# A change to a kernel

A Trainium2 kernel in Tile for eight cores. Each change is traced through the code before it is run; then its result is given, and at the end why.

## The inputs

From the reference program:

~~~python
D_MODEL = 1024
BATCH = 1
SEQ = 512
DEPTH = 1
CHUNK = 64
Q_BLOCK = 128
MEM_LEN = 256
HEAD_DIM = 64
BR_W = 512
N_BRANCH = 4
A_HEADS = BR_W // (2 * HEAD_DIM)
F_HEADS = BR_W // HEAD_DIM
CONV_W = BR_W
CONV_K = 31
SC_W = BR_W
SC_K = 3
IN_COLS = 3 * BR_W + (3 * BR_W + F_HEADS) + 2 * CONV_W + 3 * SC_W
X_HEADS = 4
X_HEAD_DIM = 128
X_W = X_HEADS * X_HEAD_DIM
D_FF = 2816
FFN_K = 3
EPS = 1e-6
kernel_name = "hybrid_parallel_gated_streaming_encoder"
_drawn_inputs = setup_float32
def setup_float32(seed: int = 0) -> dict:
    key = jax.random.key(0)
    ks = iter(jax.random.split(key, 48))
    L, D = DEPTH, D_MODEL
    def nrm(shape, scale):
        return jax.random.normal(next(ks), shape, jnp.float32) * scale
    def gain(shape):
        return 1.0 + nrm(shape, 0.05)
    return {
        "x": nrm((BATCH, SEQ, D), 1.0),
        "mem": nrm((BATCH, MEM_LEN, D), 1.0),
        "norm_mix_pre": gain((L, D)),
        "norm_mix_post": gain((L, D)),
        "w_in": nrm((L, D, IN_COLS), D ** -0.5),
        "b_fgt": 2.0 + nrm((L, F_HEADS), 0.1),
        "lam_q1": nrm((L, HEAD_DIM), 0.1),
        "lam_k1": nrm((L, HEAD_DIM), 0.1),
        "lam_q2": nrm((L, HEAD_DIM), 0.1),
        "lam_k2": nrm((L, HEAD_DIM), 0.1),
        "diff_norm": gain((L, 2 * HEAD_DIM)),
        "b_glu": nrm((L, 2 * CONV_W), 0.02),
        "conv_dw": nrm((L, CONV_K, CONV_W), CONV_K ** -0.5),
        "conv_dw_b": nrm((L, CONV_W), 0.02),
        "conv_ln_g": gain((L, CONV_W)),
        "conv_ln_b": nrm((L, CONV_W), 0.02),
        "sc_w": nrm((L, SC_K, SC_W), SC_K ** -0.5),
        "w_branch": nrm((L, N_BRANCH, BR_W, D), BR_W ** -0.5),
        "w_gate": nrm((L, D, N_BRANCH * D), D ** -0.5),
        "b_gate": nrm((L, N_BRANCH * D), 0.02),
        "w_out": nrm((L, D, D), D ** -0.5),
        "norm_x_pre": gain((L, D)),
        "norm_x_post": gain((L, D)),
        "norm_mem": gain((L, D)),
        "w_xq": nrm((L, D, X_W), D ** -0.5),
        "w_xkv": nrm((L, D, 2 * X_W), D ** -0.5),
        "w_xo": nrm((L, X_W, D), X_W ** -0.5),
        "norm_ffn_pre": gain((L, D)),
        "norm_ffn_post": gain((L, D)),
        "w_up": nrm((L, D, 2 * D_FF), D ** -0.5),
        "ffn_dw": nrm((L, FFN_K, 2 * D_FF), FFN_K ** -0.5),
        "ffn_dw_b": nrm((L, 2 * D_FF), 0.02),
        "w_down": nrm((L, D_FF, D), D_FF ** -0.5),
    }
def setup_float32(seed=0):
    import zlib
    import numpy as np
    out = dict(_drawn_inputs(seed))
    spreads = {}
    factors = {'b_fgt': 40.664,
     'lam_q1': 200.0,
     'lam_k2': 200.0,
     'b_glu': 7.569,
     'conv_dw_b': 4.499,
     'conv_ln_g': 2.99,
     'conv_ln_b': 8.0,
     'b_gate': 8.0,
     'ffn_dw_b': 4.171,
     'diff_norm': 3.879,
     'lam_k1': 8.0}
    for name, (base, spread) in spreads.items():
        noise = np.random.default_rng([zlib.crc32(name.encode()), seed]).standard_normal(out[name].shape)
        drawn = base * np.exp(spread * noise) if base else spread * noise
        out[name] = __import__('jax').numpy.asarray(drawn.astype(out[name].dtype))
    for name, factor in factors.items():
        out[name] = (out[name] * factor).astype(out[name].dtype)
    return out
def setup_inputs():
    return {k: jnp.asarray(v).astype(jnp.bfloat16) for k, v in setup_float32(0).items()}
~~~

## The kernel

This version passes the check below. Parts that the changes do not touch are left out, as marked.

~~~python
from concourse import mybir
import concourse.bass as bass
BF = mybir.dt.bfloat16
F32 = mybir.dt.float32
A = mybir.AluOpType
ACTF = mybir.ActivationFunctionType
AX = mybir.AxisListType
G = [list(range(8))]
EPS = 1e-6
SH = ("core_a", "core_b", "hbm")
def input_shard_spec():
    return {
# ... lines 13 to 21 left out
def kernel(tc, ins, outs):
    nc = tc.nc
    V, S, P, T, SY = nc.vector, nc.scalar, nc.gpsimd, nc.tensor, nc.sync
    out = outs[0]
    x, mem = ins["x"][0], ins["mem"][0]
    w_in, w_gate, w_up = ins["w_in"][0], ins["w_gate"][0], ins["w_up"][0]
# ... lines 28 to 33 left out
    def after(i, j):
        tc.add_manual_dep(i.ins, j.ins.name, dep_sync, reason="pace")
    def order(i, j):
        tc.add_manual_dep(i.ins, j.ins.name, dep_order, reason="order")
# ... lines 38 to 46 left out
                self.last = i
                return i
            return call
    V, S, T = Pinned(nc.vector), Pinned(nc.scalar), Pinned(nc.tensor)
    from contextlib import ExitStack
    with ExitStack() as es:
        C = es.enter_context(tc.sbuf_pool(name="c", bufs=1))
# ... lines 54 to 61 stand in the diff
            return PM.tile(list(shape), dt, tag="mm", name="mm")
        def sc_(shape=(128, 512), dt=F32):
            return PA.tile(list(shape), dt, tag="sc", name="sc")
        def tp(shape=(128, 1024), dt=BF):
            return PT.tile(list(shape), dt, tag="tp", name="tp")
        def sm(shape=(128, 512), dt=F32):
            return PS.tile(list(shape), dt, tag="sm", name="sm")
        warm = C.tile([128, 512], BF, name="warm")
        V.memset(warm[:], 0.0)
        ident = C.tile([128, 128], BF, name="ident")
        P.memset(ident[:], 1.0)
        P.affine_select(out=ident[:], in_=ident[:], pattern=[[-1, 128]], compare_op=A.is_equal, fill=0.0, base=0, channel_multiplier=1)
        epsc = C.tile([128, 1], F32, name="epsc")
        V.memset(epsc[:], EPS)
        prow = C.tile([64, 128], BF, name="prow")
        V.memset(prow[:], 0.0)
# ... lines 78 to 80 left out
        csall = K.tile([128, 8, 2, 256], BF, name="csall")
# ... lines 82 to 86 left out
        finall = K.tile([128, 8, 512], BF, name="finall")
        cc = es.enter_context(tc.collective(
            replica_groups=G, sems=10,
            shared_outs=[stall[:], csall[:], afall[:], xkvall[:], mixT[:], hfall[:], rsb[:], finall[:]]))
        def send(sem, dst, src, acq, **kw):
            inc = cc.remote_dma_broadcast_einops(dst, src, remote_sem=cc.sems[sem], **kw)
            t = cc.last_trigger
# ... lines 94 to 99 stand in the diff
        w_in_r = w_in.rearrange("(k p) c -> p k c", p=128)
        base = (spid // 4) * 1536 + (spid % 4) * 128
        def load_qkv(i):
            SY.dma_start(out=wqkv[:, :, i * 128:(i + 1) * 128], in_=w_in_r[:, :, bass.ds(base + i * 512, 128)])
        load_qkv(2)
        SY.dma_start(out=wqkv[:, :, 384:386], in_=w_in_r[:, :, bass.ds((spid % 4) * 2 + 3072, 2)])
        load_qkv(0)
        load_qkv(1)
        bft = C.tile([128, 2], BF, name="bft")
        SY.dma_start(out=bft[:], in_=ins["b_fgt"][:, bass.ds((spid % 4) * 2, 2)].to_broadcast([128, 2]))
        crow = C.tile([48, 64], BF, name="crow")
        SY.dma_start(out=crow[32:34, :], in_=ins["b_glu"][0].rearrange("(u c) -> u c", u=2)[:, bass.ds(spid * 64, 64)])
        wcs = W.tile([128, 8, 5, 64], BF, name="wcs")
        def load_cs(i):
            SY.dma_start(out=wcs[:, :, i, :], in_=w_in_r[:, :, bass.ds(spid * 64 + (3080 + i * 512), 64)])
        load_cs(0)
        load_cs(1)
        SY.dma_start(out=prow[32:36, :], in_=ins["b_gate"][0].rearrange("(n c) -> n c", n=4)[:, bass.ds(spid * 128, 128)])
        for i in range(2, 5):
            load_cs(i)
        wg = W.tile([128, 8, 4, 128], BF, name="wg", tag="w2")
        wg_r = w_gate.rearrange("(k p) c -> p k c", p=128)
        pace = []
        for n in range(4):
            pace.append(SY.dma_start(out=wg[:, :, n, :], in_=wg_r[:, :, bass.ds(spid * 128 + n * 1024, 128)]))
# ... lines 125 to 127 left out
        pace.append(SY.dma_start(out=wxkv[:], in_=ins["w_xkv"][0].rearrange("(k p) c -> p k c", p=128)))
        wbr = ins["w_branch"][0]
# ... lines 130 to 135 left out
        bup = ins["ffn_dw"][0]
        bub = ins["ffn_dw_b"][0]
        for gv in range(2):
            for kt in range(3):
                w = 128 if kt < 2 else 96
                SY.dma_start(out=prow2[gv * 9 + kt * 3: gv * 9 + kt * 3 + 3, 0:w],
# ... lines 142 to 149 stand in the diff
        P.affine_select(out=mask2[:, 1, :], in_=mask2[:, 1, :], pattern=[[-1, 128]], compare_op=A.is_ge, fill=-1e30, base=0, channel_multiplier=1)
        vm2 = C.tile([128, 2, 2, 128], BF, name="vm2")
        P.memset(vm2[:], 1.0)
        P.memset(vm2[:, 1, 0, 64:128], 0.0)
        P.memset(vm2[:, 1, 1, 0:64], 0.0)
        ftab = C.tile([128, 2], F32, name="ftab")
        P.memset(ftab[:, 0:1], 0.0)
        P.memset(ftab[:, 1:2], 1.0)
        tri = C.tile([128, 512], F16, name="tri")
        P.memset(tri[:], 1.0)
        P.affine_select(out=tri[:, 0:128], in_=tri[:, 0:128], pattern=[[1, 128]], compare_op=A.is_ge, fill=0.0, base=0, channel_multiplier=-1)
        mhalf = C.tile([128, 4], F32, name="mhalf")
        P.memset(mhalf[:], -0.5)
        onef = C.tile([1, 128], F32, name="onef")
        P.memset(onef[:], 1.0)
        ones1k = C.tile([128, 128], F32, name="ones1k")
        P.memset(ones1k[:], 1.0 / 1024)
        P.dma_start(out=crow[0:31, :], in_=ins["conv_dw"][0])
        P.dma_start(out=crow[31:32, :], in_=ins["conv_dw_b"][:])
        P.dma_start(out=crow[34:35, :], in_=ins["conv_ln_g"][:])
        P.dma_start(out=crow[35:36, :], in_=ins["conv_ln_b"][:])
        P.dma_start(out=crow[36:39, :], in_=ins["sc_w"][0])
        lamt = C.tile([1, 4, 64], BF, name="lamt")
        for i, n in enumerate(("lam_q1", "lam_k1", "lam_q2", "lam_k2")):
            P.dma_start(out=lamt[:, i, :], in_=ins[n][:])
        P.dma_start(out=prow[36:37, :], in_=ins["diff_norm"][:])
        P.dma_start(out=prow[8:16, :], in_=ins["norm_mem"][0].rearrange("(k p) -> k p", p=128))
        P.dma_start(out=prow[16:24, :], in_=ins["norm_x_pre"][0].rearrange("(k p) -> k p", p=128))
        P.dma_start(out=prow[24:32, :], in_=ins["norm_ffn_pre"][0].rearrange("(k p) -> k p", p=128))
        identf = C.tile([128, 128], F32, name="identf")
        V.tensor_copy(identf[:], ident[:])
        pairs = C.tile([128, 64], F32, name="pairs")
        V.tensor_tensor(pairs[:], identf[:, 0:64], identf[:, 64:128], A.add)
        pair = C.tile([128, 2, 64], F32, name="pair")
        V.tensor_scalar(pair[:], pairs[:].unsqueeze(1).to_broadcast([128, 2, 64]), 1.0 / 1024, None, A.mult)
        s16 = C.tile([128, 16], F32, name="s16")
        V.tensor_reduce(s16[:], identf[:].rearrange("p (r j) -> p j r", j=16), AX.X, A.add)
# ... lines 187 to 190 left out
        pw = mm()
# ... lines 192 to 195 left out
        hT = W.tile([128, 8, 512], BF, name="hT", tag="w4")
        xn = K.tile([128, 4, 1024], BF, name="xn", tag="b1")
        qT = K.tile([128, 512], BF, name="qT")
        kT = K.tile([128, 512], BF, name="kT")
# ... lines 200 to 202 left out
        gmix = C.tile([128, 8], F32, name="gmix")
        def rstd(dst, src, **kw):
            S.activation(dst, src, ACTF.Ln, bias=epsc[:], **kw)
            return S.activation(dst, dst, ACTF.Exp, scale=-0.5)
        def tt(t):
            return slice(t * 128, (t + 1) * 128)
        def square(t):
            sqj = R.tile([128, 1024], BF, name="sqj", tag="st%d" % (t % 2))
            if t % 2 == 0:
                S.activation(sqj[:], xs[:, t, :], ACTF.Square, accum_out=ss[:, t:t + 1])
            else:
                V.tensor_tensor_reduce(sqj[:], xs[:, t, :], xs[:, t, :], 1.0, 0.0, A.mult, A.add, ss[:, t:t + 1])
        def scale(t):
            rstd(rs[:, t:t + 1], ss[:, t:t + 1], scale=1.0 / 1024)
        def xnorm(t):
# ... lines 218 to 236 stand in the diff
            V.tensor_copy(fg[:, 2 * b:2 * b + 2, :], pvs[b][:, :, 128:130])
        def vevict(b):
            V.tensor_tensor(v0[:, 2 * b:2 * b + 2, :], pvs[b][:, :, 0:128], vm[:, 0:1, :].to_broadcast([128, 2, 128]), A.mult)
            V.tensor_tensor(v1[:, 2 * b:2 * b + 2, :], pvs[b][:, :, 0:128], vm[:, 1:2, :].to_broadcast([128, 2, 128]), A.mult)
        pqk = [sc_(), sc_()]
        def qk(i, t0, t1):
            cols = slice(t0 * 128, t1 * 128)
            for k in range(8):
                T.matmul(pqk[i][:, cols], lhsT=wqkv[:, k, i * 128:(i + 1) * 128], rhs=hT[:, k, cols], start=(k == 0), stop=(k == 7),
                         skip_group_check=True)
        square(0)
        square(1)
        scale(0)
# ... lines 250 to 293 stand in the diff
        V.scalar_tensor_tensor(fa[:], f1[:], -1.0, f1[:], A.mult, A.max)
        fe = C.tile([128, 4, 2], F32, name="fe")
        S.activation(fe[:], fa[:], ACTF.Exp, scale=-1.0)
        fl = C.tile([128, 4, 2], F32, name="fl")
        lnop = S.activation(fl[:], fe[:], ACTF.Ln, bias=1.0)
        V.tensor_scalar(f1[:], f1[:], 0.0, None, A.min)
# ... lines 300 to 333 stand in the diff
            for c in range(2):
# ... lines 335 to 342 stand in the diff
                V.tensor_tensor_reduce(st[:, 0:L], sct[i][c][:, 0:L], cb[:, c, 0:L], -0.125, 3e38, A.add, A.min, nmx[:, c:c + 1])
                S.activation(pe[:, c, 0:L], st[:, 0:L], ACTF.Exp, bias=nmx[:, c:c + 1], scale=-1.0, accum_out=rsum[:, c:c + 1])
        ptst = {}
        def a_turn(i):
            for c in range(2):
                ptp = tp([128, 4, 128])
                for j in range(i + 1):
                    T.transpose(ptp[:, j, :], pet[i][:, c, j * 128:(j + 1) * 128], ident[:])
                ptst[i, c] = pts = R.tile([128, 4, 128], BF, name="pts%d" % c)
                if c == 0:
                    V.tensor_copy(pts[:, 0:i + 1, :], ptp[:, 0:i + 1, :])
                else:
                    S.copy(pts[:, 0:i + 1, :], ptp[:, 0:i + 1, :])
        def a_values(i):
            avt[i] = av = sm([128, 2, 128])
            for c in range(2):
                vv = (v0, v1)[c]
                for j in range(i + 1):
                    T.matmul(av[:, c, :], lhsT=ptst[i, c][:, j, :], rhs=vv[:, j, :], start=(j == 0), stop=(j == i))
        def a_norm(i):
# ... lines 363 to 429 stand in the diff
        P.memset(u2[64:128, 0:29], 0.0)
        P.memset(u2[64:128, 541:542], 0.0)
        V.scalar_tensor_tensor(u2[0:64, 30:286], psg[0:64, 0, :], ccol[0:64, 32:33], glu[0:64, :], A.add, A.mult)
# ... lines 433 to 514 stand in the diff
        var = C.tile([128, 4], F32, name="var")
        V.tensor_tensor(var[:], stt[:, 0], stt[:, 0], A.mult)
        V.tensor_tensor(var[:], stt[:, 1], var[:], A.subtract)
        V.tensor_scalar(var[:], var[:], 0.0, EPS, A.max, A.add)
# ... lines 519 to 527 stand in the diff
        pyn = tp([128, 2, 128])
        for b in range(4):
            h = b // 2
            T.transpose(pyn[h * 64:(h + 1) * 64, b % 2, :], yn[:, b, :], ident[:], tile_position=(0, h * 64))
        dd = K.tile([128, 256], BF, name="dd")
        V.tensor_scalar(dd[:], pyn[:].rearrange("p a t -> p (a t)"), chalf[:, 34:35], chalf[:, 35:36], A.mult, A.add)
        tc_ = K.tile([128, 256], BF, name="tc_")
        ctanh = S.activation(tc_[:], dd[:], ACTF.Tanh)
# ... lines 536 to 543 stand in the diff
        for k in range(4):
            pace.append(SY.dma_start(out=wo[:, 2 * k:2 * k + 2, :], in_=wo_r[:, 2 * k:2 * k + 2, :]))
        xo_ = K.tile([128, 512], BF, name="xo_")
        for h in range(2):
            SY.dma_start(out=xo_[h * 64:(h + 1) * 64, :], in_=x[bass.ds(spid * 64, 64), h * 512:(h + 1) * 512])
        gb = {}
        for n in ("norm_mix_post", "norm_x_post", "norm_ffn_post"):
            gb[n] = C.tile([128, 512], BF, name="g_" + n)
            for h in range(2):
                SY.dma_start(out=gb[n][h * 64:(h + 1) * 64, :], in_=ins[n][:, h * 512:(h + 1) * 512].to_broadcast([64, 512]))
        wxq = W.tile([128, 8, 512], BF, name="wxq", tag="w2")
        wxq_r = ins["w_xq"][0].rearrange("(k p) c -> p k c", p=128)
# ... lines 556 to 558 left out
        wxo_r = ins["w_xo"][0].rearrange("(k p) c -> p k c", p=128)
# ... lines 560 to 563 left out
        for gv in range(2):
            for k in range(2):
                pace.append(SY.dma_start(out=wu[:, 4 * k:4 * k + 4, gv, :], in_=wu_r[:, 4 * k:4 * k + 4, bass.ds(spid * 352 + gv * 2816, 352)]))
        wd = W.tile([128, 3, 1024], BF, name="wd", tag="w1")
        wdn = ins["w_down"][0]
        pace.append(SY.dma_start(out=wd[:, 0:2, :], in_=wdn[0:256].rearrange("(k p) c -> p k c", p=128)))
        pace.append(SY.dma_start(out=wd[0:96, 2, :], in_=wdn[256:352]))
        for a, b in zip(pace, pace[2:]):
            after(b, a)
        S.activation(C.tile([128, 1], F32, name="dln")[:], epsc[:], ACTF.Ln)
        mix = K.tile([128, 512], BF, name="mix")
        prods = [R.tile([128, 512], BF, name="prc%d" % n, tag=t) for n, t in enumerate(("pe", "pe", "pts0", "pts0"))]
        def br_cs(n):
            ps = mm()
            for k in range(8):
                T.matmul(ps[:], lhsT=wbcs[n * 64:(n + 1) * 64, k, :], rhs=csall[n * 64:(n + 1) * 64, k].rearrange("p h t -> p (h t)"),
                         start=(k == 0), stop=(k == 7))
            V.tensor_tensor(prods[2 + n][:], gate[:, 2 + n, :], ps[:], A.mult)
        def br_af(n):
            ps = sc_()
            for k in range(4):
                T.matmul(ps[:], lhsT=wb[:, n, k, :], rhs=afall[:, n * 4 + k, :], start=(k == 0), stop=(k == 3))
            V.tensor_tensor(prods[n][:], gate[:, n, :], ps[:], A.mult)
        br_cs(1)
        br_af(0)
        V.tensor_tensor(prods[3][:], prods[3][:], prods[0][:], A.add)
        br_af(1)
        V.tensor_tensor(prods[3][:], prods[3][:], prods[1][:], A.add)
        br_cs(0)
        V.tensor_tensor(mix[:], prods[3][:], prods[2][:], A.add)
        t_mix = send(5, mixT[:], mix[:], mixT[:], rearrange="R p (S t) -> S p R t")
        mss = C.tile([128, 2], F32, name="mss")
        mT = K.tile([128, 8, 256], BF, name="mT")
        for t in range(2):
            sqj = R.tile([128, 1024], BF, name="sqj", tag="st%d" % (t % 2))
            S.activation(sqj[:], ms[:, t, :], ACTF.Square, accum_out=mss[:, t:t + 1])
            V.tensor_scalar(mss[:, t:t + 1], mss[:, t:t + 1], 1.0 / 1024, EPS, A.mult, A.add)
            P.tensor_tensor(mss[:, t:t + 1], mss[:, t:t + 1], mhalf[:, 0:1], A.pow)
            V.tensor_scalar(ms[:, t, :], ms[:, t, :], mss[:, t:t + 1], None, A.mult)
            pt = tp([128, 8, 128])
            for k in range(8):
                T.transpose(pt[:, k, :], ms[:, t, k * 128:(k + 1) * 128], ident[:])
            V.tensor_tensor(mT[:, :, t * 128:(t + 1) * 128], pt[:], pcol[:, 8:16].unsqueeze(2).to_broadcast([128, 8, 128]), A.mult)
        px = sm([128, 256])
# ... lines 608 to 610 left out
        S.copy(xkvm[:], px[:])
        send(4, xkvall[:], xkvm[:], xkvall[:], repeat="R p f -> S p R f")
        xv = K.tile([128, 2, 512], BF, name="xv")
        for mb in range(2):
            pt = tp([128, 4, 128])
            for h in range(4):
                T.transpose(pt[:, h, :], xkvall[:, 4 + h, mb * 128:(mb + 1) * 128], ident[:])
            S.copy(xv[:, mb, :], pt[:].rearrange("p h c -> p (h c)"))
        pp3 = tp([128, 128])
        T.transpose(pp3[:, 0:48], prow2[:], ident[0:48, 0:48])
        fcol = C.tile([128, 48], F32, name="fcol")
        V.tensor_copy(fcol[:], pp3[:, 0:48])
        def sumsq(src, nm):
            sq = R.tile([128, 512], BF, name="nsq", tag="pts1")
            s1 = C.tile([128, 1], F32, name="ns1" + nm)
            S.activation(sq[:], src, ACTF.Square, accum_out=s1[:])
            return s1
        def row_rstd(src, nm):
            s1 = sumsq(src, nm)
            p1 = sm([128, 1])
# ... lines 631 to 634 left out
        def post_norm(py, g, res, nm, full=True):
# ... lines 636 to 639 left out
            V.scalar_tensor_tensor(xb[:], yg[:], r1[:], res[:], A.mult, A.add)
# ... lines 641 to 643 left out
            V.scalar_tensor_tensor(xf[:], yg[:], r1[:], res[:], A.mult, A.add)
            return xb, xf
        def gain_T(xb, c0, nm):
            pt = tp([128, 4, 2, 64])
            for j in range(4):
                T.transpose(pt[:, j].rearrange("p h t -> p (h t)"), xb[:, j * 128:(j + 1) * 128], ident[:])
            xT = K.tile([128, 2, 4, 64], BF, name="xT" + nm)
            V.tensor_tensor(xT[:].rearrange("p h j t -> p j h t"), pt[:],
                            pcol[:, c0:c0 + 8].rearrange("p (h j) -> p j h", h=2).unsqueeze(3).to_broadcast([128, 4, 2, 64]), A.mult)
            return xT
        py = mm()
        for k in range(8):
            for h in range(2):
                T.matmul(py[h * 64:(h + 1) * 64, :], lhsT=mixT[:, k, :], rhs=wo[:, k, h * 512:(h + 1) * 512],
                         start=(k == 0), stop=(k == 7), tile_position=(0, h * 64))
# ... lines 659 to 661 left out
        pq = mm([128, 4, 64])
# ... lines 663 to 667 left out
        psx2 = mm([128, 2, 256])
        for hp in range(2):
            for e in range(2):
                T.matmul(psx2[e * 64:(e + 1) * 64, hp, :], lhsT=xq[:, hp * 2 + e, :], rhs=xkvall[:, hp * 2 + e, :],
                         start=True, stop=True, tile_position=(0, e * 64))
        xnm = C.tile([128, 2], F32, name="xnm")
        V.tensor_reduce(xnm[:], psx2[:], AX.X, A.max, negate=True)
# ... lines 675 to 677 left out
        for hp in range(2):
            S.activation(xp[:, hp, :], psx2[:, hp, :], ACTF.Exp, bias=xnm[:, hp:hp + 1], scale=r2[:], accum_out=xsum[:, hp:hp + 1])
        V.reciprocal(xsum[:], xsum[:])
        ptx = tp([128, 2, 2, 128])
        for hp in range(2):
            V.tensor_scalar(xp[:, hp, :], xp[:, hp, :], xsum[:, hp:hp + 1], None, A.mult)
            for mb in range(2):
                T.transpose(ptx[:, hp, mb, :], xp[:, hp, mb * 128:(mb + 1) * 128], ident[:])
        xpT = K.tile([128, 2, 2, 128], BF, name="xpT")
        V.tensor_copy(xpT[:], ptx[:])
        pox = mm([128, 4, 64])
# ... lines 689 to 693 left out
        S.copy(oxT[:], pox[:])
        pxo = mm()
        for k in range(4):
            for h in range(2):
                T.matmul(pxo[h * 64:(h + 1) * 64, :], lhsT=oxT[:, k, :], rhs=wxo[:, k, h * 512:(h + 1) * 512],
                         start=(k == 0), stop=(k == 3), tile_position=(0, h * 64))
# ... lines 700 to 703 left out
        V.tensor_scalar(sd[:], pairs[:], s1[:], None, A.mult)
        prb = sm([128, 64])
# ... lines 706 to 709 left out
        V.tensor_tensor(hfn[:], hfT[:].rearrange("p h j t -> p (h j) t"), rb[:].unsqueeze(1).to_broadcast([128, 8, 64]), A.mult)
        send(6, hfall[:], hfn[:], hfall[:], repeat="R p k t -> S p k R t")
        junk = C.tile([128, 1], F32, name="junk")
        S.activation(junk[:], epsc[:], ACTF.Silu)
        act = K.tile([128, 3, 512], BF, name="act")
        for kt in range(3):
# ... lines 716 to 722 stand in the diff
                c0 = gv * 9 + kt * 3
                cbias = 18 + gv * 3 + kt
                z = R.tile([128, 514], BF, name="z%d" % gv, tag="st%d" % gv)
                u = R.tile([128, 512], BF, name="u%d" % gv, tag=("pe", "pts0")[gv])
                P.memset(z[:, 0:2], 0.0)
                S.copy(z[0:w, 2:514], ps[0:w, :])
                V.tensor_scalar(u[0:w, :], z[0:w, 2:514], fcol[0:w, c0 + 2:c0 + 3], fcol[0:w, cbias:cbias + 1], A.mult, A.add)
                V.scalar_tensor_tensor(u[0:w, :], z[0:w, 1:513], fcol[0:w, c0 + 1:c0 + 2], u[0:w, :], A.mult, A.add)
                V.scalar_tensor_tensor(u[0:w, :], z[0:w, 0:512], fcol[0:w, c0:c0 + 1], u[0:w, :], A.mult, A.add)
                uu.append(u)
            sg = R.tile([128, 512], BF, name="sg", tag="pts1")
            lastsilu = S.activation(sg[0:w, :], uu[0][0:w, :], ACTF.Silu)
            V.tensor_tensor(act[0:w, kt, :].rearrange("p (m s j) -> p s m j", s=8, m=4),
                            sg[0:w, :].rearrange("p (s m j) -> p s m j", s=8, m=4),
                            uu[1][0:w, :].rearrange("p (s m j) -> p s m j", s=8, m=4), A.mult)
        S.activation(junk[:], epsc[:], ACTF.Ln)
        dn = K.tile([128, 2, 4, 512], BF, name="dn", tag="b1")
# ... lines 740 to 746 stand in the diff
        for h in range(2):
            for m in range(4):
                T.matmul(pd[h, m][:], lhsT=act[0:96, 2, m * 128:(m + 1) * 128], rhs=wd[0:96, 2, h * 512:(h + 1) * 512], start=False, stop=True)
                if m % 2 == 0:
                    S.copy(dn[:, h, m, :], pd[h, m][:])
                else:
                    V.tensor_copy(dn[:, h, m, :], pd[h, m][:])
            send(7 + h, rsb[:, h], dn[:, h], rsb[:, h], rearrange="R (S j) m c -> S (R j) m c", sizes={"S": 8})
        pf = mm()
        for h in range(2):
            for m in range(4):
                T.matmul(pf[h * 64:(h + 1) * 64, :], lhsT=sel[:, m, :], rhs=rsb[:, h, m, :], start=(m == 0), stop=(m == 3),
                         tile_position=(0, h * 64))
        fin, _ = post_norm(pf, gb["norm_ffn_post"], x2, "e", full=False)
        send(9, finall[:], fin[:], finall[:], repeat="R p f -> S p R f")
        for h in range(2):
            SY.dma_start(out=out[0].rearrange("(r t) (h c) -> h t r c", r=8, h=2)[h], in_=finall[h * 64:(h + 1) * 64])
~~~

## The check

Each version is built for the chip and then run in the instruction-level simulator with its race detector on. The run must end, and the outputs must be finite and agree with the reference within bounds. A version can fail by a data race, a semaphore race, a deadlock, NaN or inf, wrong values, a read of memory that it has not written, or a refusal by the build. The simulator fills memory that was never written with NaN and refuses most reads of bytes that still belong to an earlier tile. Tile gives a tile its slot at its first write; tiles of one tag take their slots in the order in which the code first writes them, while other ready work may be reordered; a deadlock over slots is found when the kernel is built.

## Change 1, to the kernel above

~~~diff
--- before.py
+++ after.py
@@ -54,8 +54,8 @@
         W = es.enter_context(tc.sbuf_pool(name="w", bufs=1))
         K = es.enter_context(tc.sbuf_pool(name="k", bufs=1))
         R = es.enter_context(tc.sbuf_pool(name="r", bufs=2))
-        PM = es.enter_context(tc.psum_pool(name="pm", bufs=3))
-        PA = es.enter_context(tc.psum_pool(name="pa", bufs=2))
+        PM = es.enter_context(tc.psum_pool(name="pm", bufs=2))
+        PA = es.enter_context(tc.psum_pool(name="pa", bufs=3))
         PT = es.enter_context(tc.psum_pool(name="pt", bufs=2))
         PS = es.enter_context(tc.psum_pool(name="ps", bufs=1))
         def mm(shape=(128, 512), dt=F32):
@@ -94,6 +94,8 @@
             cc.wait_inc(cc.sems[sem], inc, acquire=[acq])
             return t
         xs = W.tile([128, 4, 1024], BF, name="xs", tag="w3")
+        prow1 = C.tile([8, 128], BF, name="prow1")
+        nc.scalar.dma_start(out=prow1[:], in_=ins["norm_mix_pre"][0].rearrange("(k p) -> k p", p=128))
         for t in range(4):
             SY.dma_start(out=xs[:, t, :], in_=x[t * 128:(t + 1) * 128, :])
         wqkv = W.tile([128, 8, 386], BF, name="wqkv", tag="w1")
@@ -142,8 +144,6 @@
                              in_=bup[:, bass.ds(spid * 352 + (gv * 2816 + kt * 128), w)])
                 SY.dma_start(out=prow2[18 + gv * 3 + kt: 19 + gv * 3 + kt, 0:w],
                              in_=bub.unsqueeze(0)[:, bass.ds(spid * 352 + (gv * 2816 + kt * 128), w)])
-        prow1 = C.tile([8, 128], BF, name="prow1")
-        P.dma_start(out=prow1[:], in_=ins["norm_mix_pre"][0].rearrange("(k p) -> k p", p=128))
         mask2 = C.tile([128, 2, 128], BF, name="mask2")
         P.memset(mask2[:], 0.0)
         P.memset(mask2[0:64, 0, 64:128], -1e30)
@@ -218,19 +218,19 @@
             V.tensor_scalar(xn[:, t, :], xs[:, t, :], rs[:, t:t + 1], None, A.mult)
         pts_ = {}
         def turn(t):
-            pts_[t] = pt = tp([128, 8, 128])
+            pts_[t] = ab = [tp([128, 5, 128]), mm([128, 3, 128], BF)]
             for k in range(8):
-                T.transpose(pt[:, k, :], xn[:, t, k * 128:(k + 1) * 128], ident[:])
+                T.transpose(ab[k // 5][:, k % 5, :], xn[:, t, k * 128:(k + 1) * 128], ident[:])
         def evict(t):
-            pt = pts_[t]
-            V.tensor_tensor(hT[:, 0:4, tt(t)], pt[:, 0:4, :], gmix[:, 0:4].unsqueeze(2).to_broadcast([128, 4, 128]), A.mult)
-            for k in range(4, 8):
-                S.activation(hT[:, k, tt(t)], pt[:, k, :], ACTF.Copy, scale=gmix[:, k:k + 1])
+            a, b = pts_[t]
+            V.tensor_tensor(hT[:, 0:5, tt(t)], a[:], gmix[:, 0:5].unsqueeze(2).to_broadcast([128, 5, 128]), A.mult)
+            for k in range(5, 8):
+                S.activation(hT[:, k, tt(t)], b[:, k - 5, :], ACTF.Copy, scale=gmix[:, k:k + 1])
         pvs = {}
         def vproj(t):
             bb = t % 2
             if bb == 0:
-                pvs[t // 2] = mm([128, 2, 130])
+                pvs[t // 2] = (sm, sc_)[t // 2]([128, 2, 130])
             for k in range(8):
                 T.matmul(pvs[t // 2][:, bb, :], lhsT=hT[:, k, tt(t)], rhs=wqkv[:, k, 256:386], start=(k == 0), stop=(k == 7))
         def fget(b):
@@ -250,44 +250,42 @@
         square(2)
         xnorm(0)
         turn(0)
-        pp1 = sm([128, 8], BF)
+        pp1 = mm([128, 8], BF)
         T.transpose(pp1[:, 0:8], prow1[:], ident[0:8, 0:8])
-        V.tensor_copy(gmix[:], pp1[:, 0:8])
         square(3)
         scale(1)
         scale(2)
+        V.tensor_copy(gmix[:], pp1[:, 0:8])
         xnorm(1)
         turn(1)
+        scale(3)
+        xnorm(2)
         evict(0)
-        xnorm(2)
-        scale(3)
+        turn(2)
+        xnorm(3)
         vproj(0)
-        turn(2)
         evict(1)
-        xnorm(3)
+        turn(3)
         vproj(1)
-        turn(3)
         evict(2)
         qk(0, 0, 2)
         vproj(2)
+        evict(3)
+        fget(0)
+        vproj(3)
+        qk(0, 2, 4)
+        fget(1)
         vgrp = vpid // 4
         mask = C.tile([128, 128], BF, name="mask")
         V.tensor_copy(mask[:].unsqueeze(1), mask2[:, bass.ds(vgrp, 1), :])
-        vm = C.tile([128, 2, 128], BF, name="vm")
-        V.tensor_copy(vm[:].unsqueeze(1), vm2[:, bass.ds(vgrp, 1), :, :])
         isF = C.tile([128, 1], F32, name="isF")
         V.tensor_copy(isF[:], ftab[:, bass.ds(vgrp, 1)])
         isA = C.tile([128, 1], F32, name="isA")
         V.tensor_scalar(isA[:], isF[:], -1.0, 1.0, A.mult, A.add)
         isF8 = C.tile([128, 1], F32, name="isF8")
         V.tensor_scalar(isF8[:], isF[:], -8.0, None, A.mult)
-        evict(3)
-        fget(0)
-        qk(0, 2, 3)
-        vproj(3)
-        fget(1)
-        qk(0, 3, 4)
-        qk(1, 0, 4)
+        expo = C.tile([128, 1], F32, name="expo")
+        V.tensor_scalar(expo[:], isA[:], -0.5, None, A.mult)
         f1 = C.tile([128, 4, 2], F32, name="f1")
         V.tensor_tensor(f1[:], fg[:], bft[:].unsqueeze(1).to_broadcast([128, 4, 2]), A.add)
         fa = C.tile([128, 4, 2], F32, name="fa")
@@ -300,34 +298,60 @@
         V.tensor_tensor(f1[:], f1[:], fl[:], A.subtract)
         fhl = C.tile([128, 4, 2], F16, name="fhl")
         V.tensor_scalar(fhl[:], f1[:], isF8[:], 60000.0, A.mult, A.min)
-        vevict(0)
+        vm = C.tile([128, 2, 128], BF, name="vm")
+        V.tensor_copy(vm[:].unsqueeze(1), vm2[:, bass.ds(vgrp, 1), :, :])
+        S.activation(C.tile([128, 1], F32, name="dtanh")[:], epsc[:], ACTF.Tanh)
+        qk(1, 0, 4)
         vevict(1)
         S.copy(qT[:], pqk[0][:])
         V.tensor_copy(kT[:], pqk[1][:])
+        vevict(0)
+        psg = mm([128, 2, 256])
+        def c_in(i):
+            for k in range(8):
+                for th in range(2):
+                    T.matmul(psg[th * 64:(th + 1) * 64, i, :], lhsT=wcs[:, k, i, :], rhs=hT[:, k, th * 256:(th + 1) * 256],
+                             start=(k == 0), stop=(k == 7), tile_position=(0, th * 64))
+        c_in(0)
+        ccp = mm([128, 128], BF)
+        T.transpose(ccp[0:64, 0:39], crow[0:39, :], ident[0:39, 0:39])
+        T.transpose(ccp[64:128, 0:39], crow[0:39, :], ident[0:39, 0:39], tile_position=(0, 64))
+        ccol = C.tile([128, 39], F32, name="ccol")
+        V.tensor_copy(ccol[:], ccp[:, 0:39])
+        chalf = C.tile([128, 39], F32, name="chalf")
+        V.tensor_scalar(chalf[:], ccol[:], 0.5, None, A.mult)
+        cw = C.tile([128, 16], BF, name="cw")
+        P.memset(cw[64:128, 15:16], 0.0)
+        V.tensor_copy(cw[0:64, :], chalf[0:64, 0:31:2])
+        V.tensor_copy(cw[64:128, 0:15], chalf[64:128, 1:30:2])
+        id2 = C.tile([128, 64], BF, name="id2")
+        V.tensor_copy(id2[:], pairs[:])
+        dw2 = C.tile([128, 16, 64], BF, name="dw2")
+        P.tensor_tensor(dw2[:], id2[:].unsqueeze(1).to_broadcast([128, 16, 64]), cw[:].unsqueeze(2).to_broadcast([128, 16, 64]), A.mult)
+        cbias = C.tile([128, 1], F32, name="cbias")
+        P.memset(cbias[64:128, :], 0.0)
+        V.tensor_copy(cbias[0:64, :], ccol[0:64, 31:32])
+        id2x = C.tile([128, 65], BF, name="id2x")
+        V.memset(id2x[:, 64:65], 1.0)
+        V.tensor_copy(id2x[:, 0:64], pairs[:])
         cb = K.tile([128, 2, 512], F32, name="cb")
-        pcb = [mm(), mm()]
+        pcb = [sc_(), sc_()]
         for h in range(2):
             ps = pcb[h]
             for b in range(4):
                 T.matmul(ps[:, b * 128:512], lhsT=fhl[:, b, h:h + 1].to_broadcast([128, 128]),
                          rhs=tri[:, 0:512 - b * 128], start=(b == 0), stop=(b == 3), skip_group_check=True)
-        lp = C.tile([1, 2, 64], F32, name="lp")
-        V.tensor_tensor(lp[:], lamt[:].rearrange("p (a b) c -> p a b c", b=2)[:, :, 0, :],
-                        lamt[:].rearrange("p (a b) c -> p a b c", b=2)[:, :, 1, :], A.mult)
-        lsum = C.tile([1, 2], F32, name="lsum")
-        V.tensor_reduce(lsum[:], lp[:], AX.X, A.add)
-        lex = C.tile([1, 2], F32, name="lex")
-        S.activation(lex[:], lsum[:], ACTF.Exp)
-        nlam = C.tile([1, 1], F32, name="nlam")
-        V.tensor_tensor(nlam[:], lex[:, 1:2], lex[:, 0:1], A.subtract)
-        V.tensor_scalar(nlam[:], nlam[:], -0.2, None, A.add)
         S.copy(cb[:, 0, :], pcb[0][:])
         V.tensor_copy(cb[:, 1, :], pcb[1][:])
         afT = K.tile([128, 512], BF, name="afT")
         sct, pet, rst, avt, ybt = {}, {}, {}, {}, {}
         def a_scores(i):
             L = 128 * (i + 1)
-            sct[i] = sc = [sc_(), sc_()]
+            if L <= 256:
+                pair_ = sc_([128, 2, 256])
+                sct[i] = sc = [pair_[:, 0, :], pair_[:, 1, :]]
+            else:
+                sct[i] = sc = [sc_(), sc_()]
             for c in range(2):
                 T.matmul(sc[c][:, 0:L], lhsT=qT[c * 64:(c + 1) * 64, i * 128:(i + 1) * 128], rhs=kT[c * 64:(c + 1) * 64, 0:L],
                          start=True, stop=False, skip_group_check=True)
@@ -335,8 +359,8 @@
                 T.matmul(sc[c][:, L - 128:L], lhsT=ident[:], rhs=mask[:], start=False, stop=True, skip_group_check=True)
         def a_exp(i):
             L = 128 * (i + 1)
-            rst[i] = rsum = R.tile([128, 2], F32, name="rsum")
-            nmx = R.tile([128, 2], F32, name="nmx")
+            rst[i] = rsum = C.tile([128, 2], F32, name="rsum%d" % i)
+            nmx = C.tile([128, 2], F32, name="nmx%d" % i)
             pet[i] = pe = R.tile([128, 2, 512], BF, name="pe")
             for c in range(2):
                 st = R.tile([128, 512], F32, name="st%d" % c)
@@ -363,67 +387,29 @@
             rsum, av = rst[i], avt[i]
             V.reciprocal(rsum[:], rsum[:])
             V.tensor_tensor(rsum[:, 1:2], rsum[:, 1:2], coef[:], A.mult)
-            ya = R.tile([128, 128], F32, name="ya")
+            ya = C.tile([128, 128], F32, name="ya%d" % i)
             V.tensor_scalar(ya[:], av[:, 0, :], rsum[:, 0:1], None, A.mult)
             V.scalar_tensor_tensor(ya[:], av[:, 1, :], rsum[:, 1:2], ya[:], A.mult, A.add)
-            ysq = R.tile([128, 128], F32, name="ysq")
-            yss = R.tile([128, 1], F32, name="yss")
+            ysq = C.tile([128, 128], F32, name="ysq%d" % i)
+            yss = C.tile([128, 1], F32, name="yss%d" % i)
             V.tensor_tensor_reduce(ysq[:], ya[:], ya[:], 1.0 / 128, EPS, A.mult, A.add, yss[:])
-            P.tensor_tensor(yss[:], yss[:], mhalf[:, 0:1], A.pow)
+            P.tensor_tensor(yss[:], yss[:], expo[:], A.pow)
             return ya, yss
         def a_scale(i, ya, yss):
-            V.tensor_scalar(yss[:], yss[:], isA[:], isF[:], A.mult, A.add)
             ybt[i] = yb = R.tile([128, 128], BF, name="yb")
-            V.tensor_scalar(yb[:], ya[:], yss[:], None, A.mult)
+            S.activation(yb[:], ya[:], ACTF.Copy, scale=yss[:])
         def a_out(i):
             yt = tp([128, 128])
             T.transpose(yt[:], ybt[i][:], ident[:])
             S.activation(afT[:, i * 128:(i + 1) * 128], yt[:], ACTF.Copy, scale=geff[:])
         a_scores(0)
-        psg = mm([128, 2, 256])
-        for i in range(2):
-            for k in range(8):
-                for th in range(2):
-                    T.matmul(psg[th * 64:(th + 1) * 64, i, :], lhsT=wcs[:, k, i, :], rhs=hT[:, k, th * 256:(th + 1) * 256],
-                             start=(k == 0), stop=(k == 7), tile_position=(0, th * 64))
-        lps = sm([128, 1])
-        T.matmul(lps[:], lhsT=onef[:], rhs=nlam[:], start=True, stop=True)
-        coeft = C.tile([128, 2], F32, name="coeft")
-        V.memset(coeft[:], 1.0)
-        V.tensor_copy(coeft[:, 0:1], lps[:])
-        coef = C.tile([128, 1], F32, name="coef")
-        V.tensor_copy(coef[:], coeft[:, bass.ds(vgrp, 1)])
-        pp2 = sm([128, 128], BF)
-        T.transpose(pp2[:, 0:64], prow[:], ident[0:64, 0:64])
-        pcol = C.tile([128, 64], F32, name="pcol")
-        V.tensor_copy(pcol[:], pp2[:, 0:64])
-        bgh = C.tile([128, 4], F32, name="bgh")
-        V.tensor_scalar(bgh[:], pcol[:, 32:36], 0.5, None, A.mult)
-        geff = C.tile([128, 1], F32, name="geff")
-        V.tensor_scalar(geff[:], pcol[:, 36:37], 0.8, None, A.mult)
-        V.tensor_scalar(geff[:], geff[:], isA[:], isF[:], A.mult, A.add)
-        ccp = sm([128, 128], BF)
-        T.transpose(ccp[0:64, 0:39], crow[0:39, :], ident[0:39, 0:39])
-        T.transpose(ccp[64:128, 0:39], crow[0:39, :], ident[0:39, 0:39], tile_position=(0, 64))
-        ccol = C.tile([128, 39], F32, name="ccol")
-        V.tensor_copy(ccol[:], ccp[:, 0:39])
-        chalf = C.tile([128, 39], F32, name="chalf")
-        V.tensor_scalar(chalf[:], ccol[:], 0.5, None, A.mult)
-        cw = C.tile([128, 16], BF, name="cw")
-        P.memset(cw[64:128, 15:16], 0.0)
-        V.tensor_copy(cw[0:64, :], chalf[0:64, 0:31:2])
-        V.tensor_copy(cw[64:128, 0:15], chalf[64:128, 1:30:2])
-        id2 = C.tile([128, 64], BF, name="id2")
-        V.tensor_copy(id2[:], pairs[:])
-        dw2 = C.tile([128, 16, 64], BF, name="dw2")
-        P.tensor_tensor(dw2[:], id2[:].unsqueeze(1).to_broadcast([128, 16, 64]), cw[:].unsqueeze(2).to_broadcast([128, 16, 64]), A.mult)
-        cbias = C.tile([128, 1], F32, name="cbias")
-        P.memset(cbias[64:128, :], 0.0)
-        V.tensor_copy(cbias[0:64, :], ccol[0:64, 31:32])
+        a_scores(1)
+        c_in(1)
         a_exp(0)
+        a_exp(1)
         glu = K.tile([128, 256], BF, name="glu")
         gl = S.activation(glu[:], psg[:, 1, :], ACTF.Tanh, bias=chalf[:, 33:34], scale=0.5)
-        a_scores(1)
+        a_turn(0)
         V.tensor_scalar(glu[:], glu[:], 1.0, None, A.add)
         u2 = K.tile([128, 542], BF, name="u2")
         P.memset(u2[0:64, 0:30], 0.0)
@@ -433,82 +419,102 @@
         V.scalar_tensor_tensor(u2[64:128, 285:541], psg[64:128, 0, :], ccol[64:128, 32:33], glu[64:128, :], A.add, A.mult)
         V.tensor_copy(u2[64:128, 29:285], u2[0:64, 30:286])
         V.tensor_copy(u2[0:64, 286:542], u2[64:128, 285:541])
-        a_turn(0)
-        psx = mm([128, 2, 256])
-        psc = mm([128, 256])
+        a_scores(2)
+        pss = {}
         def s_in(i):
-            dst = {2: psx[:, 0, :], 3: psx[:, 1, :], 4: psc[:]}[i]
+            if i == 2:
+                pss[0] = mm([128, 2, 256])
+            if i == 4:
+                pss[1] = mm([128, 256])
+            dst = pss[1][:] if i == 4 else pss[0][:, i - 2, :]
             for k in range(8):
                 for th in range(2):
                     T.matmul(dst[th * 64:(th + 1) * 64, :], lhsT=wcs[:, k, i, :], rhs=hT[:, k, th * 256:(th + 1) * 256],
                              start=(k == 0), stop=(k == 7), tile_position=(0, th * 64))
         s_in(2)
-        a_exp(1)
+        a_exp(2)
         a_values(0)
+        a_turn(1)
         pc = mm()
-        for m in range(16):
-            a = m % 2
-            T.matmul(pc[a * 64:(a + 1) * 64, :], lhsT=dw2[:, m, :], rhs=u2[:, 2 * m:2 * m + 512],
-                     start=(m < 2), stop=(m >= 14), tile_position=(0, a * 64))
-        a_scores(2)
+        def c_dw(m0):
+            for m in range(m0, m0 + 8):
+                a = m % 2
+                T.matmul(pc[a * 64:(a + 1) * 64, :], lhsT=dw2[:, m, :], rhs=u2[:, 2 * m:2 * m + 512],
+                         start=(m < 2), stop=(m >= 14), tile_position=(0, a * 64))
+        c_dw(0)
+        lp = C.tile([1, 2, 64], F32, name="lp")
+        V.tensor_tensor(lp[:], lamt[:].rearrange("p (a b) c -> p a b c", b=2)[:, :, 0, :],
+                        lamt[:].rearrange("p (a b) c -> p a b c", b=2)[:, :, 1, :], A.mult)
+        lsum = C.tile([1, 2], F32, name="lsum")
+        V.tensor_reduce(lsum[:], lp[:], AX.X, A.add)
+        lex = C.tile([1, 2], F32, name="lex")
+        S.activation(lex[:], lsum[:], ACTF.Exp)
+        nlam = C.tile([1, 1], F32, name="nlam")
+        V.tensor_tensor(nlam[:], lex[:, 1:2], lex[:, 0:1], A.subtract)
+        V.tensor_scalar(nlam[:], nlam[:], -0.2, None, A.add)
+        lps = tp([128, 1], F32)
+        T.matmul(lps[:], lhsT=onef[:], rhs=nlam[:], start=True, stop=True)
+        coeft = C.tile([128, 2], F32, name="coeft")
+        V.memset(coeft[:], 1.0)
+        V.tensor_copy(coeft[:, 0:1], lps[:])
+        coef = C.tile([128, 1], F32, name="coef")
+        V.tensor_copy(coef[:], coeft[:, bass.ds(vgrp, 1)])
+        pp2 = tp([128, 128])
+        T.transpose(pp2[:, 0:64], prow[:], ident[0:64, 0:64])
+        pcol = C.tile([128, 64], F32, name="pcol")
+        V.tensor_copy(pcol[:], pp2[:, 0:64])
+        bgh = C.tile([128, 4], F32, name="bgh")
+        V.tensor_scalar(bgh[:], pcol[:, 32:36], 0.5, None, A.mult)
+        geff = C.tile([128, 1], F32, name="geff")
+        V.tensor_scalar(geff[:], pcol[:, 36:37], 0.8, None, A.mult)
+        V.tensor_scalar(geff[:], geff[:], isA[:], isF[:], A.mult, A.add)
         y0 = a_norm(0)
-        a_turn(1)
+        a_scores(3)
+        a_values(1)
+        a_scale(0, *y0)
+        a_out(0)
+        a_exp(3)
+        c_dw(8)
+        a_turn(2)
+        y1 = a_norm(1)
         ycT = K.tile([128, 512], BF, name="ycT")
         S.activation(ycT[:], pc[:], ACTF.Identity, bias=cbias[:])
-        a_exp(2)
-        a_scale(0, *y0)
-        a_out(0)
-        a_values(1)
         s_in(3)
-        a_scores(3)
-        y1 = a_norm(1)
-        a_turn(2)
-        pyc = mm([128, 4, 64])
+        pyc = tp([128, 4, 65], F32)
         for b in range(4):
-            T.matmul(pyc[:, b, :], lhsT=ycT[:, b * 128:(b + 1) * 128], rhs=id2[:], start=True, stop=True)
-        s_in(4)
+            T.matmul(pyc[:, b, :], lhsT=ycT[:, b * 128:(b + 1) * 128], rhs=id2x[:], start=True, stop=True)
         yv = K.tile([128, 4, 64], F32, name="yv")
-        V.tensor_copy(yv[:], pyc[:])
+        S.copy(yv[:], pyc[:, :, 0:64])
         ysqc = K.tile([128, 4, 64], F32, name="ysqc")
-        S.activation(ysqc[:], pyc[:], ACTF.Square)
+        S.activation(ysqc[:], pyc[:, :, 0:64], ACTF.Square)
         stm = C.tile([128, 2, 4], F32, name="stm")
-        V.tensor_reduce(stm[:, 0, :], yv[:], AX.X, A.add)
+        V.tensor_copy(stm[:, 0, :].unsqueeze(2), pyc[:, :, 64:65])
         V.tensor_reduce(stm[:, 1, :], ysqc[:], AX.X, A.add)
         send(0, stall[:], stm[:].rearrange("p a b -> p (a b)"), stall[:], repeat="R p f -> S p R f")
-        a_exp(3)
+        a_values(2)
         a_scale(1, *y1)
         a_out(1)
-        a_values(2)
+        a_turn(3)
+        y2 = a_norm(2)
+        s_in(4)
         sxb = K.tile([128, 2, 256], BF, name="sxb")
-        S.copy(sxb[:], psx[:])
+        S.copy(sxb[:], pss[0][:])
         gate = K.tile([128, 4, 512], BF, name="gate")
         pgs = {}
-        def g_mm(n):
-            pgs[n] = ps = mm()
-            for k in range(8):
-                T.matmul(ps[:], lhsT=wg[:, k, n, :], rhs=hT[:, k, :], start=(k == 0), stop=(k == 7))
+        def g_mm(n, h):
+            if h == 0:
+                pgs[n] = mm()
+            for k in range(h * 4, h * 4 + 4):
+                T.matmul(pgs[n][:], lhsT=wg[:, k, n, :], rhs=hT[:, k, :], start=(k == 0), stop=(k == 7))
         def g_ev(n):
             S.activation(gate[:, n, :], pgs[n][:], ACTF.Tanh, bias=bgh[:, n:n + 1], scale=0.5)
             V.tensor_scalar(gate[:, n, :], gate[:, n, :], 0.5, 0.5, A.mult, A.add)
-        g_mm(0)
-        y2 = a_norm(2)
-        a_turn(3)
-        g_ev(0)
+        a_values(3)
         a_scale(2, *y2)
         a_out(2)
-        w2 = K.tile([128, 258], BF, name="w2")
-        P.memset(w2[0:64, 0:2], 0.0)
-        V.tensor_tensor(w2[:, 2:258], psc[:], sxb[:, 0, :], A.mult)
-        V.tensor_copy(w2[64:128, 0:2], w2[0:64, 256:258])
-        yS = K.tile([128, 256], BF, name="yS")
-        V.tensor_scalar(yS[:], w2[:, 2:258], ccol[:, 38:39], None, A.mult)
-        V.scalar_tensor_tensor(yS[:], w2[:, 1:257], ccol[:, 37:38], yS[:], A.mult, A.add)
-        V.scalar_tensor_tensor(yS[:], w2[:, 0:256], ccol[:, 36:37], yS[:], A.mult, A.add)
-        V.tensor_tensor(yS[:], yS[:], sxb[:, 1, :], A.mult)
-        send(1, csall[64:128], yS[:], csall[64:128], repeat="R (h c) t -> S c R h t", sizes={"h": 2})
-        a_values(3)
-        g_mm(1)
+        g_mm(0, 0)
         y3 = a_norm(3)
+        g_mm(0, 1)
         stt = C.tile([128, 2, 4], F32, name="stt")
         V.tensor_reduce(stt[:].rearrange("p a b -> p (a b)"), stall[:].rearrange("p r s -> p s r"), AX.X, A.add)
         V.tensor_scalar(stt[:], stt[:], 1.0 / 512, None, A.mult)
@@ -519,9 +525,19 @@
         P.tensor_tensor(var[:], var[:], mhalf[:], A.pow)
         a_scale(3, *y3)
         a_out(3)
-        g_ev(1)
         send(2, afall[:], afT[:], afall[:], repeat="R p f -> S p R f")
-        g_mm(2)
+        g_ev(0)
+        w2 = K.tile([128, 258], BF, name="w2")
+        P.memset(w2[0:64, 0:2], 0.0)
+        V.tensor_tensor(w2[:, 2:258], pss[1][:], sxb[:, 0, :], A.mult)
+        V.tensor_copy(w2[64:128, 0:2], w2[0:64, 256:258])
+        yS = K.tile([128, 256], BF, name="yS")
+        V.tensor_scalar(yS[:], w2[:, 2:258], ccol[:, 38:39], None, A.mult)
+        V.scalar_tensor_tensor(yS[:], w2[:, 1:257], ccol[:, 37:38], yS[:], A.mult, A.add)
+        V.scalar_tensor_tensor(yS[:], w2[:, 0:256], ccol[:, 36:37], yS[:], A.mult, A.add)
+        V.tensor_tensor(yS[:], yS[:], sxb[:, 1, :], A.mult)
+        send(1, csall[64:128], yS[:], csall[64:128], repeat="R (h c) t -> S c R h t", sizes={"h": 2})
+        g_mm(1, 0)
         yn = K.tile([128, 4, 64], BF, name="yn")
         for b in range(4):
             V.tensor_scalar(yn[:, b, :], yv[:, b, :], stt[:, 0, b:b + 1], var[:, b:b + 1], A.subtract, A.mult)
@@ -536,8 +552,13 @@
         yC = K.tile([128, 256], BF, name="yC")
         V.scalar_tensor_tensor(yC[:], tc_[:], 1.0, dd[:], A.add, A.mult)
         send(3, csall[0:64], yC[:], csall[0:64], repeat="R (h c) t -> S c R h t", sizes={"h": 2})
-        g_mm(3)
+        g_mm(1, 1)
+        g_ev(1)
+        g_mm(2, 0)
+        g_mm(2, 1)
         g_ev(2)
+        g_mm(3, 0)
+        g_mm(3, 1)
         g_ev(3)
         wo = W.tile([128, 8, 1024], BF, name="wo")
         wo_r = ins["w_out"][0].rearrange("(k p) c -> p k c", p=128)
@@ -716,7 +737,7 @@
             w = 128 if kt < 2 else 96
             uu = []
             for gv in range(2):
-                ps = (mm, sc_)[gv]()
+                ps = (sc_, mm)[gv]()
                 for k in range(8):
                     T.matmul(ps[0:w, :], lhsT=wu[:, k, gv, kt * 128:kt * 128 + w], rhs=hfall[:, k].rearrange("p r t -> p (r t)"),
                              start=(k == 0), stop=(k == 7))
@@ -740,7 +761,7 @@
         def tpf():
             return tp((128, 512), F32)
         pd = {}
-        for (h, m), f in zip([(h, m) for h in range(2) for m in range(4)], (tpf, tpf, sm, mm, sc_, mm, sc_, mm)):
+        for (h, m), f in zip([(h, m) for h in range(2) for m in range(4)], (tpf, tpf, sm, sc_, mm, sc_, mm, sc_)):
             pd[h, m] = f()
             for kt in range(2):
                 T.matmul(pd[h, m][:], lhsT=act[:, kt, m * 128:(m + 1) * 128], rhs=wd[:, kt, h * 512:(h + 1) * 512], start=(kt == 0), stop=False)
~~~

### Trace

1. Hunks in order.
 - Pools: `PM` 3 to 2 banks, `PA` 2 to 3; `PT` 2 and `PS` 1 stay, so 8 banks.
 - `prow1` is loaded earlier, from the ACT queue instead of Pool.
 - `turn`/`evict` split into a `tp` tile (5 blocks) and an `mm` tile (3 blocks); `pvs[0]` goes to `sm`, `pvs[1]` to `sc_`; `pp1` goes to `mm`.
 - The prologue is reordered and `expo` is added.
 - `c_in(0)`, `ccp`, `id2x` move up or are new; `pcb` goes to `sc_`; `a_scores` puts both components of i = 0, 1 into one bank.
 - `rsum`, `nmx`, `ya`, `ysq`, `yss` move from pool R to C; `a_scale` goes to ACT.
 - Convolution, lambda, `pp2` and gates are reordered; the `pyc` sum column is new.
 - Send 2 now precedes send 1; `g_mm` is halved.
 - FFN: bank choice in `ps` and `pd`.

2. Pool sizes and `prow1`. 2 + 3 + 2 + 1 = 8 banks of 2 KiB, the whole of PSUM. `prow1` is filled by a plain DMA from ACT, a legal HWDGE copy with no cast, and `T.transpose(pp1[:, 0:8], prow1[:], ...)` follows it as a tracked read. Closed.

3. `turn` and `evict`. k = 0 gives `ab[0][:, 0]`, k = 4 `ab[0][:, 4]`, k = 5 `ab[1][:, 0]`, k = 7 `ab[1][:, 2]`. The eviction takes `hT[:, 0:5]` from `a` and k = 5..7 from `b[:, k - 5, :]`, the same blocks. 5 x 128 x 2 = 1280 B fits a bank. One PSUM input per VectorE instruction. Closed.

4. Does tag `mm` deadlock with two slots? First writes: `pw` s0, b0 s1, `pp1` s0 (assuming `pw` is done with), b1 s0 after the `gmix` copy, which the code places before `turn(1)`. b2 takes s1 after `evict(0)`, printed before `turn(2)`; b3 takes s0 after `evict(1)`. `psg` takes s1 after `evict(2)`, `ccp` s0 after `evict(3)`. `pss[0]` takes s0 after the `ccol` copy; `pc` takes s1 after the `u2` writes have read `psg`, all printed before `c_dw(0)`. `pss[1]` takes s1 after the `ycT` activation. `pgs[0]` takes s0 after `S.copy(sxb[:], pss[0][:])`; `pgs[1]` takes s0 after `g_ev(0)`, `pgs[2]` s1 after the `w2` multiply and `pgs[3]` s0 after `g_ev(1)`. Every release is printed before the need, so no cycle.

5. Tag `sc`, three slots. First writes: `pqk[0]` s0 (`qk(0, 0, 2)`), `pvs[1]` s1 (`vproj(2)`), `pqk[1]` s2. The `qT`, `kT` copies and `vevict(1)` free all three before `pcb`. `pcb` takes two, `pair_` for i = 0 the third, `pair_` for i = 1 a bank freed by a `cb` copy. `a_scores(2)` needs two: one from the other `cb` copy, one after `a_exp(0)`, printed earlier. `a_scores(3)` needs the bank of i = 1 (`a_exp(1)`) and one of i = 2 (`a_exp(2)`), both earlier. Closed.

6. Tags `sm` and `tp`. `pvs[0]` leaves `sm` after `fget(0)` and `vevict(0)`. Then each `a_values(i + 1)` comes after `a_norm(i)`: the code gives norm 0, values 1, norm 1, values 2, norm 2, values 3. In `tp`, `turn(2)` follows `evict(0)`; `lps`, `pp2`, `yt` and `pyc` each have their reader printed before two further tiles. No cycle.

7. Do `a_scores` groups survive sharing a bank? For i = 0, L = 128 and `pair_ = sc_([128, 2, 256])` is 512 fp32 per partition, exactly one 2 KiB bank; `sc[0]` is columns 0-255, `sc[1]` columns 256-511. The first loop issues, for c = 0 then c = 1, `T.matmul(sc[c][:, 0:L], ..., start=True, stop=False, skip_group_check=True)`. A second `for c in range(2):` (line 334, printed between the hunks) then issues `T.matmul(sc[c][:, L - 128:L], lhsT=ident[:], rhs=mask[:], start=False, stop=True, ...)`. So both groups are open at once on all 128 partitions of one bank.

8. By hand for i = 0. Matmul c = 0 clears the bank's bits, writes columns 0-127 and sets their bits. Matmul c = 1 has `start=True` too: the Trainium skill's PSUM page says such a matmul clears the written-bits over the whole 2 KiB bank for the quadrants it writes, so the bits of 0-127 go clear while the data stays; it then sets 256-383. Mask matmul c = 0, `start=False`, on columns 0-127: bits clear, so it overwrites. `sc[0]` now holds only the mask, 0 or -1e30, with QK lost. Mask matmul c = 1 on 256-383 finds its bits set and adds correctly.

9. For i = 1, L = 256: c = 0 writes 0-255, c = 1 writes 256-511 and clears 0-255, then the mask of c = 0 on 128-255 overwrites the diagonal block; columns 0-127 keep their scores. For i = 2, 3 the components have separate `sc_()` banks, as all had before, and nothing is lost. `skip_group_check=True` removes the group check's objection.

10. Effect. `a_exp` takes finite numbers: `sct[i][c]` plus `cb`. Rows 0-127 of component 0 get a near-uniform softmax over allowed keys in place of one following QK; rows 128-255 are wrong in the diagonal block. On the four F cores component 0 is a whole head; on the A cores it is the first map of the difference. `nmx` and `rsum` stay finite, since each row has an allowed key. Result: finite and wrong, carried by `afT` to every core.

11. `expo` = `isA` x -0.5: A cores give power -0.5, F cores power 0, hence 1, replacing the old select. `yss` is at least EPS. ACT `Copy` with a [128, 1] scale is legal. Sound.

12. `pyc` with `id2x`: column 64 is ones over 128 partitions, the sum over both tap halves, which equals the old reduction of `yv`; 4 x 65 x 4 = 1040 B. These are single closed matmuls, so clearing does no harm. `c_in(0)` ends with k = 7 before `c_in(1)` starts in `psg`, and the two `th` halves are different quadrants. `pcb` uses `start=(b == 0)` only. Sound.

13. `coef`, `geff`, `pcol`, `cbias`, `dw2` are written before their printed readers. Sends 0 to 3 keep their own `cc.sems`. FFN `pd` takes tp 2, sm 1, sc 3, mm 2, matching the slots. The R to C move adds only a few KiB; the total cannot be formed from the printed lines.

14. Weighing: the one fault is the second `start=True` in the shared bank of `pair_`. It is certain on any schedule that issues TensorE in code order, raises no error and gives finite wrong scores. What stays open is whether the output bounds are tight enough to notice; a whole lost diagonal block in half of the score maps should exceed them. The forecast is wrong values.

Verdict before the run: it gives wrong values (chance of passing: 8 in 100).

### Result

The version failed with a data race.

~~~text
concourse.bass_interp.WorkerRaceCondition: Worker process crashed during simulation: 1 (exit code 1), 2 (exit code 1), 3 (exit code 1), 4 (exit code 1), 5 (exit code 1), 6 (exit code 1), 7 (exit code 1), 8 (exit code 1)
Worker 1 raised bass_rust.PsumBankConflict: PSUM bank conflict (core 0): PE WRITE(sc_492) and the earlier PE WRITE(sc_492) both use PSUM bank 3, partitions 0-31, and nothing orders them: the earlier instruction is PE instruction #254 and engine PE is only synchronized with PE instructions through #200. PSUM collision: two Tensor Engine matmuls from different row tiles (stationary operands at SBUF partitions 0 and 64, tiling mode 64x128) write the same PSUM bank quadrant (partitions 0-127 and 0-127) without ordering. The PE array runs different row tiles of one tiling mode concurrently; on trn2 [cut]
Prior Instruction I-493 :  PE Matmult wait:S[DVE_88]>=40 out=[dt.float32@sc_492_set:[[512, 128], [1, 128]]] in=[dt.bfloat16@kT_262_set:[[512, 64], [1, 128]], dt.bfloat16@qT_261_set:[[512, 64], [1, 128]]] start_tensor_calc=True stop_tensor_calc=False tile_size=(64, 128) tile_position=(0, 0) ldweights=False  layer=timed_kernel
Current Instruction I-494 :  PE Matmult out=[dt.float32@sc_492_set+256:[[512, 128], [1, 128]]] in=[dt.bfloat16@kT_262_set+32768:[[512, 64], [1, 128]], dt.bfloat16@qT_261_set+32768:[[512, 64], [1, 128]]] start_tensor_calc=True stop_tensor_calc=False tile_size=(64, 128) tile_position=(64, 0) ldweights=False  layer=timed_kernel
Prior Instruction Traceback:
File "kernel.py", line 405, in kernel
a_scores(0)
File "kernel.py", line 356, in a_scores
T.matmul(sc[c][:, 0:L], lhsT=qT[c * 64:(c + 1) * 64, i * 128:(i + 1) * 128], rhs=kT[c * 64:(c + 1) * 64, 0:L],
File "kernel.py", line 44, in call
i = f(*a, **kw)
Current Instru
~~~

## Trying a fix

The message names two writes of `sc_492` in bank 3: I-493 reads `kT`, `qT` from partition 0, I-494 from partition 64, offset 256. Both come from the first loop of `a_scores(0)`: c = 0 and c = 1 use different row tiles and may run at once, and queue order does not separate them. The change's `pair_` put them in one bank; `a_scores(1)` repeats it. Step 7 saw the shared bank and step 8 the second `start=True` that clears the first group's bits, but neither saw the collision. Each component needs its own bank, which cures both; splitting only the accumulation flags would leave the collision. Four score tiles do not fit three slots, so `a_exp(0)` must be printed before `a_scores(1)`. The other changed tiles printed have no pair of row tiles in one bank.

~~~diff
--- before.py
+++ after.py
@@ -348,9 +348,5 @@
         def a_scores(i):
             L = 128 * (i + 1)
-            if L <= 256:
-                pair_ = sc_([128, 2, 256])
-                sct[i] = sc = [pair_[:, 0, :], pair_[:, 1, :]]
-            else:
-                sct[i] = sc = [sc_(), sc_()]
+            sct[i] = sc = [sc_(), sc_()]
             for c in range(2):
                 T.matmul(sc[c][:, 0:L], lhsT=qT[c * 64:(c + 1) * 64, i * 128:(i + 1) * 128], rhs=kT[c * 64:(c + 1) * 64, 0:L],
@@ -404,7 +400,7 @@
             S.activation(afT[:, i * 128:(i + 1) * 128], yt[:], ACTF.Copy, scale=geff[:])
         a_scores(0)
+        a_exp(0)
         a_scores(1)
         c_in(1)
-        a_exp(0)
         a_exp(1)
         glu = K.tile([128, 256], BF, name="glu")
~~~

Both components now have separate banks for every i, so neither row tiles nor bit clearing meet. The risk is the three `sc` slots: `a_scores(1)` takes the bank left by the last `pcb` copy and one that `a_exp(0)` frees, `a_scores(2)` one from each of the first two exponentials, `a_scores(3)` likewise later. All releases are printed first, and `a_exp` holds no TensorE work, so each engine keeps its order. PSUM stays at eight banks. A later fault may have been hidden. Chance of passing: 82 in 100.

The patched version passed the check.

The pass confirms that one bank per component removes the collision in the simulator, with values within the bounds; the patched version was not run on a chip. It cures the fault and gives up the packing for i = 0 and 1. "must be printed before" is unproven: `a_exp` issues no TensorE work, so the move changes no engine's own order, and no run tested it alone. "Each component needs its own bank" is also stricter than the rule: an ordering between the two row tiles would keep them from colliding in a shared bank, but in the printed order the second `start=True` would then still clear the first group's bits while that group is open.

## Why change 1 failed

The deciding rule is in the message and on the Trainium skill's PSUM page: different row tiles may not write one bank and quadrant at the same time, and software must keep them apart. Before the change `[sc_(), sc_()]` gave each component its own bank. A chip would be harmed: the page reports error 1004 for such pairs at 4 or more fp32 columns, and these write 128.

The trace in hindsight. Steps 7 and 8 quoted both matmuls with `start=True` and saw that they share one bank, but took them to run one after the other. Neither asked which array rows they use, though the printed `lhsT=qT[c * 64:(c + 1) * 64, ...]` shows it; step 14 is false where it calls the second `start=True` the one fault and says that it raises no error. Issue in code order does not keep the two row tiles from running at once. Step 12 asked about quadrants for `c_in`, where the tiles differ by column, yet the row question was not put to `a_scores`.

The cleared written-bits of steps 7 to 9 follow from the PSUM page, but no run showed them, since the conflict came first. The patched version does not have that fault: no two score groups share a bank while one is open.

Step 10's near-uniform softmax does not mention `cb`, but that does not make it false: `b_fgt` scaled by 40.664 puts the forget logits near 81, so `fl`, `fhl` and `cb` are about zero on the F cores too. Step 14's half of the score maps would be row blocks 0 and 1 of one component, 2 of 8 blocks.

To carry over. When a change packs two matmul outputs into one PSUM bank, compare the start partitions of their stationary operands: row tiles of one tiling mode at different starts may run at once, and where they write a common 32-partition quadrant they need separate banks or an ordering, whatever columns they write. Then check that a second `start=True` does not clear the bits of a group still open there.
